# A change to a kernel

A Trainium2 kernel in Tile. Each change is traced through the code before it is run; then its result is given, and at the end why.

## The inputs

From the reference program:

~~~python
D_MODEL = 2048
BATCH = 1
SEQ = 512
DEPTH = 2
NORM_EPS = 1e-6
BLOCK = 128
LRU_WIDTH = 1024
LRU_BLOCKS = 8
LRU_BLOCK_DIM = LRU_WIDTH // LRU_BLOCKS
CONV_WIDTH = 4
LRU_C = 8.0
SWA_Q_HEADS = 16
SWA_KV_HEADS = 2
SWA_HEAD_DIM = 64
SWA_GROUP = SWA_Q_HEADS // SWA_KV_HEADS
SWA_WIDTH = SWA_Q_HEADS * SWA_HEAD_DIM
SWA_KV_WIDTH = SWA_KV_HEADS * SWA_HEAD_DIM
WINDOW = 128
EVEN_SPLITS = [LRU_WIDTH, LRU_WIDTH, SWA_WIDTH, SWA_KV_WIDTH, SWA_KV_WIDTH, SWA_WIDTH]
EVEN_IN = sum(EVEN_SPLITS)
EVEN_MIX = LRU_WIDTH + SWA_WIDTH
MLA_HEADS = 8
MLA_Q_RANK = 768
MLA_KV_RANK = 512
MLA_NOPE = 128
MLA_ROPE = 64
MLA_V = 128
MLA_WIDTH = MLA_HEADS * MLA_V
ROPE_THETA = 10000.0
DIFF_HEADS = 8
DIFF_QK = 64
DIFF_V = 2 * DIFF_QK
DIFF_QK_WIDTH = DIFF_HEADS * 2 * DIFF_QK
DIFF_WIDTH = DIFF_HEADS * DIFF_V
DIFF_LAYER_IDX = 1
DIFF_LAMBDA_INIT = 0.8 - 0.6 * math.exp(-0.3 * DIFF_LAYER_IDX)
ODD_IN = sum(ODD_SPLITS)
ODD_MIX = MLA_WIDTH + DIFF_WIDTH
~~~

The reference program's inputs, by name, type and shape:

~~~text
x: float32 [1, 512, 2048]
norm_gains: float32 [2, 2048]
final_norm_gain: float32 [2048]
l0_w_in: float32 [2048, 4352]
l0_conv_w: float32 [4, 1024]
l0_conv_b: float32 [1024]
l0_gate_x_w: float32 [8, 128, 128]
l0_gate_x_b: float32 [8, 128]
l0_gate_a_w: float32 [8, 128, 128]
l0_gate_a_b: float32 [8, 128]
l0_lru_lambda: float32 [1024]
l0_sinks: float32 [16]
l0_w_out: float32 [2048, 2048]
l1_w_in: float32 [2048, 6464]
l1_q_norm: float32 [768]
l1_w_uq: float32 [768, 1536]
l1_kv_norm: float32 [512]
l1_w_ukv: float32 [512, 2048]
l1_lambda_q1: float32 [64]
l1_lambda_k1: float32 [64]
l1_lambda_q2: float32 [64]
l1_lambda_k2: float32 [64]
l1_subln: float32 [128]
l1_w_out: float32 [2048, 2048]
~~~

## The kernel

This version passes the check below.

~~~python
import math
from contextlib import ExitStack
import numpy as np
import concourse.bass as bass
from concourse import mybir
from concourse._compat import with_exitstack
F32 = mybir.dt.float32
F32R = mybir.dt.float32r
AF = mybir.ActivationFunctionType
ALU = mybir.AluOpType
AX = mybir.AxisListType
P = 128
S = 512
D = 2048
KT = D // P
NB = S // P
EPS = 1e-6
NEG = -1e30
LAMBDA_INIT = 0.8 - 0.6 * math.exp(-0.3)
NSLOT = 76
DEBUG = False
MANUAL = {mybir.EngineType.PE, mybir.EngineType.Activation, mybir.EngineType.DVE}
C_G0, C_G1, C_GF = 0, 16, 32
C_CW = 48
C_CB = C_CW + 32
C_GXB = C_CB + 8
C_GAB = C_GXB + 8
C_LAM = C_GAB + 8
C_SINK = C_LAM + 8
C_QN = C_SINK + 16
C_KVN = C_QN + 6
C_SUB = C_KVN + 4
C_SGN = C_SUB + 1
C_DL = C_SGN + 1
NSM = C_DL + 256
class Interleave:
    def __init__(self):
        self.now = 0.0
        self.tasks = []
        self.n = 0
        self.busy = False
        self.forced = 0.0
        self.pace = 1.0
    def spawn(self, gen, delay=0.0):
        self.n += 1
        self.tasks.append((self.now + delay, self.n, gen))
    def _run(self, task):
        self.tasks.remove(task)
        try:
            d = next(task[2])
        except StopIteration:
            return
        self.tasks.append((self.now + d * self.pace, task[1], task[2]))
    def tick(self):
        if self.busy:
            return
        self.busy = True
        while True:
            ready = [t for t in self.tasks if t[0] <= self.now]
            if not ready:
                break
            self._run(min(ready, key=lambda t: t[:2]))
        self.busy = False
    def until(self, cond):
        while not cond():
            t = min(self.tasks, key=lambda t: t[:2])
            if t[0] > self.now:
                self.forced += t[0] - self.now
                self.now = t[0]
            self._run(t)
@with_exitstack
def trunk_kernel(ctx: ExitStack, tc, xT, w0, w0o, wg, w1, wuq, wuk, wuv, w1o, small, cst, outT):
    nc = tc.nc
    pe, act, dve, pool = nc.tensor, nc.scalar, nc.vector, nc.gpsimd
    cp = ctx.enter_context(tc.tile_pool(name="const", bufs=1))
    wp = ctx.enter_context(tc.tile_pool(name="wts", bufs=3))
    gp = ctx.enter_context(tc.tile_pool(name="gatew", bufs=2))
    bp = ctx.enter_context(tc.tile_pool(name="work", bufs=NSLOT))
    tp = ctx.enter_context(tc.tile_pool(name="tiny", bufs=24))
    ps = ctx.enter_context(tc.tile_pool(name="psum", bufs=2, space=bass.MemoryType.PSUM))
    E = mybir.EngineType
    if MANUAL:
        ctx.enter_context(tc.manual_schedule(engines=MANUAL))
    dp = ctx.enter_context(tc.tile_pool(name="scratch", bufs=1, space=bass.MemoryType.DRAM))
    il = Interleave()
    cnt = [0]
    def nm(s):
        cnt[0] += 1
        return f"{s}_{cnt[0]}"
    def wk(name, dt=F32):
        return bp.tile([P, S], dt, name=nm(name), tag="w")
    def tiny(n, name="t"):
        return tp.tile([P, n], F32, name=nm(name), tag="tiny")
    def bank(tag, name):
        return ps.tile([P, S], F32, name=nm(name), tag=tag, bufs=2)
    def mm(out, lhsT, rhs, start, stop):
        n = 1
        for d in rhs.shape[1:]:
            n *= d
        if rhs.dtype == F32R:
            il.now += n * 0.42e-3 if n >= 256 else 0.213
        else:
            il.now += n * 1.67e-3 + 0.005
        pe.matmul(out, lhsT, rhs, start=start, stop=stop, skip_group_check=True)
    def transpose(out, in_):
        il.now += 0.142
        pe.transpose(out, in_, ident)
    def high(dst, src):
        act.activation(dst, src, AF.Copy)
    def low(dst, src, h):
        dve.tensor_tensor(dst, src, h.bitcast(F32), ALU.subtract)
    def split(src, gain=None):
        h = wk("sh", F32R)
        l = wk("sl", F32R)
        if gain is None:
            high(h, src)
            low(l, src, h)
        else:
            act.activation(h, src, AF.Identity, scale=gain)
            dve.scalar_tensor_tensor(l, src, gain, h.bitcast(F32), ALU.mult, ALU.subtract)
        return h, l
    def mm3(out, wh, wl, x, start, stop):
        mm(out, wh, x[0], start, False)
        mm(out, wh, x[1], False, False)
        mm(out, wl, x[0], False, stop)
    pieces = []
    state = {"dma": 0, "split": 0}
    class Piece:
        def __init__(self, src, n, kept=False):
            self.src, self.n, self.kept = src, n, kept
            self.i = len(pieces)
            pieces.append(self)
        def load(self):
            self.raw = wp.tile([P, 1024], F32, name=nm("wr"), tag="wr")
            nc.sync.dma_start(self.raw[:, : self.n], self.src)
        def split(self):
            n = self.n
            if self.kept:
                self.parts = [split(self.raw[:, i : i + S]) for i in range(0, n, S)]
            else:
                h = wp.tile([P, 1024], F32R, name=nm("wh"), tag="wh")
                high(h[:, :n], self.raw[:, :n])
                l = wp.tile([P, 1024], F32R, name=nm("wl"), tag="wl")
                low(l[:, :n], self.raw[:, :n], h[:, :n])
                self.parts = [(h[:, i : i + S], l[:, i : i + S]) for i in range(0, n, S)]
            self.raw = None
        def ready(self):
            last = len(pieces) - 1
            while state["split"] <= min(self.i + 1, last):
                while state["dma"] <= min(state["split"] + 2, last):
                    pieces[state["dma"]].load()
                    state["dma"] += 1
                pieces[state["split"]].split()
                state["split"] += 1
        def get(self, off, n):
            h, l = self.parts[off // S]
            return h[:, off % S : off % S + n], l[:, off % S : off % S + n]
    jobs = []
    class Job:
        def __init__(self, parts, X, done, pre=None, norm=None, tag="mm", block=None, half=None):
            self.parts, self.X, self.done, self.pre, self.norm = parts, X, done, pre, norm
            self.tag, self.block, self.half = tag, block, half
            self.acc = None
            jobs.append(self)
        def step(self, j):
            pc, off, k = self.parts[j]
            pc.ready()
            il.until(lambda: self.X[k] is not None)
            x = self.X[k]
            out = self.acc
            start, stop = j == 0, j == len(self.parts) - 1
            if self.block is None:
                wh, wl = pc.get(off, P)
                if self.half is not None:
                    c = slice(256 * self.half, 256 * self.half + 256)
                    out, x = out[:, c], (x[0][:, c], x[1][:, c])
                mm3(out, wh, wl, x, start, stop)
            else:
                c = slice(self.block * P, (self.block + 1) * P)
                mm3(out, x[0][:, c], x[1][:, c], pc.get(off, S), start, stop)
            il.tick()
        def begin(self):
            if self.pre:
                self.pre()
            if self.acc is None:
                self.acc = bank(self.tag, "acc")
        def end(self):
            acc = self.acc
            if self.norm is None or self.norm.r is not None:
                self.done(acc)
            else:
                def wait():
                    while self.norm.r is None:
                        yield 0.5
                    self.done(acc)
                il.spawn(wait())
            il.tick()
        def run(self):
            self.begin()
            for j in range(len(self.parts)):
                self.step(j)
            self.end()
    def run_pair(a, b, n):
        m = len(a.parts) - n
        for j in (a, b):
            j.begin()
            for i in range(m):
                j.step(i)
        for j in (a, b):
            for i in range(m, m + n):
                j.step(i)
            j.end()
    def big_parts(wt, m, kept=False):
        parts = []
        for hf in range(2):
            pc = Piece(wt[m, hf], 1024, kept)
            parts += [(pc, j * P, hf * 8 + j) for j in range(8)]
        return parts
    def big_job(wt, m, X, done, pre=None, norm=None):
        return Job(big_parts(wt, m), X, done, pre, norm)
    def column_rstd(parts, n, rc, cols=None):
        cols = cols or range(NB)
        t = bank("pt", "rc")
        k = len(cols)
        for i, c in enumerate(cols):
            for j, s in enumerate(parts):
                mm(t[:, i : i + 1], s[:, c * P : (c + 1) * P], ones[:, 0:1], j == 0, j == len(parts) - 1)
        dve.tensor_scalar(rc, t[:, :k], 1.0 / n, EPS, ALU.mult, ALU.add)
        pool.tensor_tensor(rc, rc, nhalf[:, 0:1].to_broadcast([P, k]), ALU.pow)
    def broadcast(rc, k, out):
        rh = tp.tile([P, k], F32R, name=nm("rh"), tag="tinyr")
        rl = tp.tile([P, k], F32R, name=nm("rl"), tag="tinyr")
        dve.tensor_copy(rh, rc)
        low(rl, rc, rh)
        t = bank("pt", "rb")[:, : k * P]
        dgs = []
        for r in (rh, rl):
            dg = wk("dg", F32R)[:, : k * P]
            dve.tensor_tensor(dg.rearrange("p (b q) -> p b q", b=k),
                              ident.unsqueeze(1).to_broadcast([P, k, P]),
                              r.bitcast(F32).unsqueeze(2).to_broadcast([P, k, P]), ALU.mult)
            dgs.append(dg)
        yield 1.5
        mm(t, onesr, dgs[0], True, False)
        mm(t, onesr, dgs[1], False, True)
        out.append(t)
    class Norm:
        def __init__(self, n):
            self.acc, self.n, self.r = None, n, None
        def add(self, src):
            if self.acc is None:
                self.acc = wk("ss")
                act.activation(self.acc, src, AF.Square)
            else:
                sq = wk("sq")
                act.activation(sq, src, AF.Square)
                dve.tensor_tensor(self.acc, self.acc, sq, ALU.add)
        def finish(self):
            out = []
            self.col = cp.tile([P, NB], F32, name=nm("rcol"))
            column_rstd([self.acc], self.n, self.col)
            yield 2.0
            yield from broadcast(self.col, NB, out)
            yield 0.8
            r = wk("rstd")
            act.activation(r, out[0], AF.Copy)
            self.r = r
            self.acc = None
    sm = cp.tile([P, NSM], F32, name="sm")
    cc = cp.tile([P, 2 * P + 2 * P + S + 2 * S], F32, name="cc")
    ident = cc[:, 0:P]
    ones = cc[:, P : 2 * P]
    smask = cc[:, 2 * P : 4 * P]
    cmask = cc[:, 4 * P : 4 * P + S]
    cosT = cc[:, 4 * P + S : 4 * P + 2 * S]
    sinT = cc[:, 4 * P + 2 * S : 4 * P + 3 * S]
    nhalf = cp.tile([P, 1], F32, name="nhalf")
    pool.memset(nhalf, -0.5)
    onesr = cp.tile([P, P], F32R, name="onesr")
    g0 = cp.tile([P, KT], F32, name="g0")
    def col(c):
        return sm[:, c : c + 1]
    X0 = [None] * KT
    n0 = Norm(D)
    first = [bank("o", "acck"), bank("o", "accv")]
    W = {}
    def first_weights(m, q):
        raw = wk("fr")
        nc.sync.dma_start(raw, w0[m, q // 2][:, (q % 2) * S : (q % 2 + 1) * S])
        return raw
    pool.dma_start(g0, small[:, C_G0 : C_G0 + KT])
    xin = [None] * KT
    raws = {}
    def load_x(k):
        xin[k] = wk("xin")
        nc.sync.dma_start(xin[k], xT[k])
    raws[0, 0] = first_weights(0, 0)
    load_x(0)
    raws[1, 0] = first_weights(1, 0)
    for k in range(1, KT):
        if k % 4 == 3 and k < KT - 1:
            for m in range(2):
                raws[m, k // 4 + 1] = first_weights(m, k // 4 + 1)
        load_x(k)
    nc.sync.dma_start(sm, small)
    nc.sync.dma_start(cc, cst)
    def early(k):
        n0.add(xin[k])
        xin[k] = None
    for k in range(KT):
        if k % 4 == 0:
            W[0] = split(raws.pop((0, k // 4)))
        if k == 0:
            X0[k] = split(xin[k], g0[:, k : k + 1])
        if k % 4 == 0:
            W[1] = split(raws.pop((1, k // 4)))
        if k:
            X0[k] = split(xin[k], g0[:, k : k + 1])
        c = slice((k % 4) * P, (k % 4 + 1) * P)
        for m in range(2):
            mm3(first[m], W[m][0][:, c], W[m][1][:, c], X0[k], k == 0, k == KT - 1)
        if k >= 4 and k % 2 == 0:
            early(k // 2 - 2)
    W.clear()
    def first_norm():
        high(onesr, ones)
        for k in range(KT):
            if xin[k] is not None:
                n0.add(xin[k])
                xin[k] = None
                yield 0.75
        yield 1.0
        yield from keys_values()
    sp4 = cp.tile([P, 8], F32, name="sp4")
    nsink = cp.tile([P, 16], F32, name="nsink")
    lam = cp.tile([P, 1], F32, name="lam")
    subs = cp.tile([P, 1], F32, name="subs")
    def parameters():
        lam8 = sm[:, C_LAM : C_LAM + 8]
        na = tiny(8)
        dve.tensor_scalar(na, lam8, -1.0, None, ALU.mult)
        ab = tiny(8)
        dve.tensor_tensor(ab, na, lam8, ALU.max)
        ey = tiny(8)
        act.activation(ey, ab, AF.Exp, scale=-1.0)
        s1 = tiny(8)
        dve.tensor_scalar(s1, ey, 2.0, None, ALU.add)
        s2 = tiny(8)
        dve.reciprocal(s2, s1)
        sr = tiny(8)
        dve.tensor_tensor(sr, ey, s2, ALU.mult)
        sq2 = tiny(8)
        dve.tensor_tensor(sq2, sr, sr, ALU.mult)
        hp = tiny(8)
        dve.tensor_scalar(hp, sq2, 1.0 / 19.0, 1.0 / 17.0, ALU.mult, ALU.add)
        for j in (15, 13, 11, 9, 7, 5, 3, 1):
            dve.tensor_tensor(hp, hp, sq2, ALU.mult)
            dve.tensor_scalar(hp, hp, 1.0 / j, None, ALU.add)
        dve.tensor_tensor(hp, hp, sr, ALU.mult)
        relu = tiny(8)
        dve.tensor_scalar(relu, na, 0.0, None, ALU.max)
        dve.scalar_tensor_tensor(sp4, hp, 2.0, relu, ALU.mult, ALU.add)
        dve.tensor_scalar(sp4, sp4, 4.0, None, ALU.mult)
        dve.tensor_scalar(nsink, sm[:, C_SINK : C_SINK + 16], -1.0, None, ALU.mult)
        dl = cp.tile([P, 64], F32, name="dl")
        lame = []
        for j in range(2):
            acc = tiny(1)
            c = C_DL + 128 * j
            dve.tensor_tensor_reduce(dl, sm[:, c : c + 64], sm[:, c + 64 : c + 128], 1.0, 0.0, ALU.mult, ALU.add, acc)
            e = tiny(1)
            act.activation(e, acc, AF.Exp)
            lame.append(e)
        dve.scalar_tensor_tensor(lam, lame[0], LAMBDA_INIT, lame[1], ALU.add, ALU.subtract)
        dve.tensor_scalar(subs, col(C_SUB), 1.0 - LAMBDA_INIT, None, ALU.mult)
        yield 0
    def evac(acc, norm, name):
        assert norm.r is not None
        z = wk(name)
        dve.tensor_tensor(z, acc, norm.r, ALU.mult)
        return z
    def stacks(z):
        a, b = wk("qa", F32R), wk("qb", F32R)
        high(a[0:64], z[0:64])
        high(b[64:128], z[64:128])
        low(a[64:128], z[0:64], a[0:64])
        low(b[0:64], z[64:128], b[64:128])
        return a, b
    def stacked_scores(out, q, hh, qs, kh, kl, ks):
        r = slice(64 * hh, 64 * hh + 64)
        mm(out, q[:, qs], kh[:, ks], True, False)
        mm(out, q[r, qs], kl[r, ks], False, True)
    kh, kl, vs = [None] * 2, [None] * 2, [None] * 2
    def keys_values():
        yield from n0.finish()
        kz = evac(first[0], n0, "kz")
        vz = evac(first[1], n0, "vz")
        first.clear()
        yield 1.5
        t = bank("pt", "vt")
        for n in range(NB):
            transpose(t[:, n * P : (n + 1) * P], vz[:, n * P : (n + 1) * P])
        for g in range(2):
            r, q = slice(64 * g, 64 * g + 64), slice(64 - 64 * g, 128 - 64 * g)
            kh[g], kl[g] = wk("kh", F32R), wk("kl", F32R)
            high(kh[g][r], kz[r])
            high(kh[g][q], kz[r])
            low(kl[g][r], kz[r], kh[g][r])
            low(kl[g][q], kz[r], kh[g][r])
        yield 1.0
        t3 = t.rearrange("p (n f) -> p n f", n=NB)
        for g in range(2):
            v = wk("vs", F32R)
            v3 = v.rearrange("p (n f) -> p n f", n=NB)
            f = slice(64 * g, 64 * g + 64)
            high(v3[:, :, 0:64], t3[:, :, f])
            low(v3[:, :, 64:128], t3[:, :, f], v3[:, :, 0:64])
            vs[g] = v
    Y0 = [None] * 16
    hs, os_, zg = {}, {}, {}
    def lru(t, xp, gw):
        xc = wk("xc")
        cw = [col(C_CW + 8 * j + t) for j in range(4)]
        dve.tensor_scalar(xc, xp[:, 0:S], cw[0], col(C_CB + t), ALU.mult, ALU.add)
        for j in range(1, 4):
            dve.scalar_tensor_tensor(xc, xp[:, j : j + S], cw[j], xc, ALU.mult, ALU.add)
        yield 4.0
        gi, th = wk("gi"), wk("th")
        xs = split(xc)
        gh = gp.tile([P, 2 * P], F32R, name=nm("gh"), tag="gh", bufs=1)
        gl = gp.tile([P, 2 * P], F32R, name=nm("gl"), tag="gl", bufs=1)
        high(gh, gw)
        low(gl, gw, gh)
        yield 3.0
        for j, (dst, b) in enumerate(((gi, C_GXB), (th, C_GAB))):
            a = bank("sc", "ga")
            mm3(a, gh[:, j * P : (j + 1) * P], gl[:, j * P : (j + 1) * P], xs, True, True)
            act.activation(dst, a, AF.Sigmoid, bias=col(b + t))
        yield 2.0
        act.activation(th, th, AF.Tanh, scale=sp4[:, t : t + 1])
        dve.scalar_tensor_tensor(gi, gi, 2.0, xc, ALU.mult, ALU.mult)
        yield 1.0
        rec = wk("rec")
        dve.tensor_scalar(rec, th, 1.0, None, ALU.add)
        dve.reciprocal(rec, rec)
        sq = wk("sqt")
        act.activation(sq, th, AF.Sqrt)
        yield 3.0
        dve.tensor_tensor(sq, sq, rec, ALU.mult)
        dve.tensor_scalar(rec, rec, 2.0, -1.0, ALU.mult, ALU.add)
        dve.tensor_tensor(gi, gi, sq, ALU.mult)
        h = wk("h")
        dve.tensor_tensor_scan(h, rec, gi, 0.0, ALU.mult, ALU.add)
        hs[t] = h
    def swa(t, z):
        g = t // 4
        q = stacks(z)
        yield 3.5
        negm, den, prs = [], [], []
        for hh in range(2):
            negm.append(tiny(4, "negm"))
            den.append(tiny(4, "den"))
            prs.append([None, None])
        for half in range(2):
            for hh in range(2):
                hd = 2 * t + hh
                sc = bank("sc", "sc").rearrange("p (a b) -> p a b", a=2)
                pr = wk("pr").rearrange("p (a b) -> p a b", a=2)
                prs[hh][half] = pr
                for i in range(2):
                    n = 2 * half + i
                    k0 = max(n - 1, 0) * P
                    stacked_scores(sc[:, i], q[hh], hh, slice(n * P, (n + 1) * P), kh[g], kl[g], slice(k0, k0 + 2 * P))
                for i in range(2):
                    n = 2 * half + i
                    w, mk = (P, smask[:, P:]) if n == 0 else (2 * P, smask)
                    c = slice(n, n + 1)
                    dve.tensor_tensor_reduce(pr[:, i, :w], sc[:, i, :w], mk, -0.125, nsink[:, hd : hd + 1],
                                             ALU.add, ALU.min, negm[hh][:, c])
                    act.activation(pr[:, i, :w], pr[:, i, :w], AF.Exp, scale=-1.0,
                                   bias=negm[hh][:, c], accum_out=den[hh][:, c])
                yield 1.2
        for hh in range(2):
            es = tiny(4, "es")
            act.activation(es, negm[hh], AF.Exp, bias=col(C_SINK + 2 * t + hh))
            dve.tensor_tensor(den[hh], den[hh], es, ALU.add)
            dve.reciprocal(den[hh], den[hh])
            for n in range(NB):
                w = P if n == 0 else 2 * P
                pr = prs[hh][n // 2]
                dve.tensor_scalar(pr[:, n % 2, :w], pr[:, n % 2, :w], den[hh][:, n : n + 1], None, ALU.mult)
        yield 3.0
        def block(hh, n, cur):
            o = P if cur and n else 0
            return prs[hh][n // 2][:, n % 2, o : o + P]
        o0, o1 = bank("o", "o0"), bank("o", "o1")
        q0, q1 = (o.rearrange("p (h b q) -> p h b q", h=2, b=2) for o in (o0, o1))
        groups = [
            (0, [(0, 0, 1), (0, 1, 0), (1, 0, 1), (1, 1, 0)], [(o0, 0, S, True)]),
            (2, [(0, 2, 1), (0, 3, 0), (1, 2, 1), (1, 3, 0)], [(o1, 0, S, True)]),
            (1, [(0, 1, 1), (1, 1, 1), (0, 2, 0), (1, 2, 0)], [(q0[:, :, 1], 0, 256, False), (q1[:, :, 0], 256, 256, False)]),
            (3, [(0, 3, 1), (1, 3, 1)], [(q1[:, :, 1], 0, 256, False)]),
        ]
        pend = None
        def attend(j, ph, pl, outs):
            st = vs[g][:, j * P : (j + 1) * P]
            for o, c, n, first_ in outs:
                mm(o, st, ph[:, c : c + n], first_, False)
                mm(o, st, pl[:, c : c + n], False, True)
        for j, blks, outs in groups:
            pt = bank("pt", "pt")
            for i, b in enumerate(blks):
                transpose(pt[:, i * P : (i + 1) * P], block(*b))
            w = len(blks) * P
            ph, pl = wk("ph", F32R), wk("pl", F32R)
            high(ph[:, :w], pt[:, :w])
            low(pl[:, :w], pt[:, :w], ph[:, :w])
            yield 1.5
            if pend:
                attend(*pend)
            pend = (j, ph, pl, outs)
        yield 1.0
        attend(*pend)
        yield 1.0
        r = wk("so")
        A, B = slice(0, 64), slice(64, 128)
        for i, o in enumerate((o0, o1)):
            c = slice(256 * i, 256 * i + 256)
            act.activation(r[A, c], o[B, 0:256], AF.Copy)
            act.activation(r[B, c], o[A, 256:512], AF.Copy)
        yield 1.5
        for i, o in enumerate((o0, o1)):
            c = slice(256 * i, 256 * i + 256)
            dve.tensor_tensor(r[A, c], r[A, c], o[A, 0:256], ALU.add)
            dve.tensor_tensor(r[B, c], r[B, c], o[B, 256:512], ALU.add)
        os_[t] = r
    def gates0(t, za, zb):
        while t not in hs or t not in os_:
            yield 1.0
        act.activation(za, za, AF.Silu)
        act.activation(zb, zb, AF.Silu)
        yield 1.8
        dve.tensor_tensor(za, hs.pop(t), za, ALU.mult)
        dve.tensor_tensor(zb, os_.pop(t), zb, ALU.mult)
        Y0[2 * t] = za
        Y0[2 * t + 1] = zb
    def layer0_jobs(t):
        def x_done(acc):
            xp = gp.tile([P, S + 4], F32, name=nm("xp"), tag="xp", bufs=1)
            dve.memset(xp[:, 0:3], 0.0)
            dve.tensor_tensor(xp[:, 3 : 3 + S], acc, n0.r, ALU.mult)
            gw = gp.tile([P, 2 * P], F32, name=nm("gw"), tag="gw")
            pool.dma_start(gw, wg[t])
            il.spawn(lru(t, xp, gw), 0.5)
        def q_done(acc):
            il.spawn(swa(t, evac(acc, n0, "qz")), 1.0)
        zs = []
        def g_done(acc):
            zs.append(evac(acc, n0, "gz"))
            if len(zs) == 2:
                il.spawn(gates0(t, *zs), 1.0)
        big_job(w0, 2 + 4 * t, X0, x_done, None, n0)
        big_job(w0, 4 + 4 * t, X0, q_done, None, n0)
        big_job(w0, 3 + 4 * t, X0, g_done, None, n0)
        big_job(w0, 5 + 4 * t, X0, g_done, None, n0)
    il.spawn(first_norm())
    il.spawn(parameters(), 14.0)
    for t in range(8):
        layer0_jobs(t)
    class Output:
        def __init__(self, wt, Y, res, sink, count):
            self.Y, self.YS, self.res, self.xr = Y, [None] * 16, res, {}
            self.next = 0
            self.jobs = [big_job(wt, m, self.YS, self.done(m, sink), self.pre(m)) for m in range(count)]
        def split_next(self):
            k = self.next
            self.YS[k] = split(self.Y[k])
            self.Y[k] = None
            self.next += 1
        def splitter(self, upto, gap):
            while self.next < upto:
                while self.Y[self.next] is None:
                    yield 0.5
                self.split_next()
                yield gap
        def fetch(self, m):
            if m < 16 and m not in self.xr:
                self.xr[m] = wk("xr")
                pool.dma_start(self.xr[m], self.res[m])
        def pre(self, m):
            def f():
                if m == 0:
                    il.spawn(self.splitter(16, 0.65))
                self.fetch(m)
                self.fetch(m + 1)
            return f
        def done(self, m, sink):
            return lambda acc: sink(m, acc, self.xr.pop(m))
    x1d = dp.tile([16, P, S], F32, name="x1d")
    X1 = [None] * 16
    n1 = Norm(D)
    def sink0(m, acc, xr):
        dve.tensor_tensor(xr, acc, xr, ALU.add)
        pool.dma_start(x1d[m], xr)
        def post():
            X1[m] = split(xr, col(C_G1 + m))
            n1.add(xr)
            if m == 15:
                yield 1.5
                yield from n1.finish()
        il.spawn(post(), 0.8)
    O0 = Output(w0o, Y0, xT, sink0, 16)
    jobs[jobs.index(O0.jobs[0]) - 1].pre = lambda: il.spawn(O0.splitter(6, 1.3), 2.0)
    Y1 = [None] * 16
    def softmax_scores(sc, n, negm, sums, scale):
        nk = (n + 1) * P
        p = wk("p")
        dve.tensor_tensor_reduce(p[:, :nk], sc[:, :nk], cmask[:, S - nk :], -scale, 3e38, ALU.add, ALU.min, negm)
        act.activation(p[:, :nk], p[:, :nk], AF.Exp, scale=-1.0, bias=negm, accum_out=sums)
        return p
    def token_major(z, out):
        t = bank("pt", "vt")
        for n in range(NB):
            transpose(t[:, n * P : (n + 1) * P], z[:, n * P : (n + 1) * P])
        yield 0.8
        v = wk("v")
        act.activation(v, t, AF.Copy)
        out.append(v)
    def weighted(o, a, n, v):
        nk = (n + 1) * P
        pt = bank("pt", "pt")
        for b in range(n + 1):
            transpose(pt[:, b * P : (b + 1) * P], a[:, b * P : (b + 1) * P])
        aT = wk("aT")
        act.activation(aT[:, :nk], pt[:, :nk], AF.Copy)
        yield 1.5
        for b in range(n + 1):
            mm(o[:, n * P : (n + 1) * P], v[:, b * P : (b + 1) * P], aT[:, b * P : (b + 1) * P], b == 0, b == n)
    ods = {}
    junk = cp.tile([P, P], F32, name="junk")
    def diff(h, st):
        v = []
        yield from token_major(st["v"], v)
        v = v[0]
        yield 1.0
        q, kt, klow = st["q"], st["kh"], st["kl"]
        st.clear()
        o = bank("o", "do")
        ssq = tiny(NB, "ssq")
        def scores(n):
            nk = (n + 1) * P
            negm, sums, pp = tiny(2, "negm"), tiny(2, "sums"), []
            for c in range(2):
                sc = bank("sc", "sc")
                w = max(nk, 256)
                stacked_scores(sc[:, :w], q[c], c, slice(n * P, (n + 1) * P), kt[c], klow, slice(0, w))
                pp.append(softmax_scores(sc, n, negm[:, c : c + 1], sums[:, c : c + 1], 0.125))
            return pp, sums
        nxt = scores(0)
        yield 2.0
        for n in range(NB):
            (pp, sums), nk = nxt, (n + 1) * P
            if n < NB - 1:
                nxt = scores(n + 1)
            rr = tiny(2, "rr")
            dve.reciprocal(rr, sums)
            dve.tensor_tensor(rr[:, 1:2], rr[:, 1:2], lam, ALU.mult)
            dve.tensor_scalar(pp[1][:, :nk], pp[1][:, :nk], rr[:, 1:2], None, ALU.mult)
            dve.scalar_tensor_tensor(pp[0][:, :nk], pp[0][:, :nk], rr[:, 0:1], pp[1][:, :nk], ALU.mult, ALU.subtract)
            yield 3.0
            pt = bank("pt", "pt")
            for b in range(n + 1):
                transpose(pt[:, b * P : (b + 1) * P], pp[0][:, b * P : (b + 1) * P])
            aT = wk("aT")
            act.activation(aT[:, :nk], pt[:, :nk], AF.Copy)
            yield 1.5
            on = o[:, n * P : (n + 1) * P]
            for b in range(n + 1):
                mm(on, aT[:, b * P : (b + 1) * P], v[:, b * P : (b + 1) * P], b == 0, b == n)
            act.activation(junk, on, AF.Square, accum_out=ssq[:, n : n + 1])
        yield 1.0
        dve.tensor_scalar(ssq, ssq, 1.0 / P, EPS, ALU.mult, ALU.add)
        pool.tensor_tensor(ssq, ssq, nhalf[:, 0:1].to_broadcast([P, NB]), ALU.pow)
        yield 1.5
        osb = wk("osb")
        for n in range(NB):
            c = slice(n * P, (n + 1) * P)
            dve.tensor_scalar(osb[:, c], o[:, c], ssq[:, n : n + 1], None, ALU.mult)
        ods[h] = osb
    def diff_gate(h, z):
        while h not in ods:
            yield 1.0
        act.activation(z, z, AF.Silu)
        osb = ods.pop(h)
        t = bank("pt", "ot")
        for n in range(NB):
            transpose(t[:, n * P : (n + 1) * P], osb[:, n * P : (n + 1) * P])
        yield 1.2
        dve.scalar_tensor_tensor(z, z, subs, t, ALU.mult, ALU.mult)
        Y1[h] = z
    def diff_jobs(h):
        st = {}
        def q_done(acc):
            z = evac(acc, n1, "dq")
            def f():
                st["q"] = stacks(z)
                yield 0
            il.spawn(f(), 1.0)
        def k_done(acc):
            z = evac(acc, n1, "dk")
            def f():
                lo = wk("kl", F32R)
                a = [wk("kh", F32R), wk("kh", F32R)]
                for c in range(2):
                    r, s = slice(64 * c, 64 * c + 64), slice(64 - 64 * c, 128 - 64 * c)
                    high(a[c][r], z[r])
                    high(a[c][s], z[r])
                    low(lo[r], z[r], a[c][r])
                st["kh"], st["kl"] = a, lo
                yield 0
            il.spawn(f(), 1.0)
        def v_done(acc):
            st["v"] = evac(acc, n1, "dv")
            il.spawn(diff(h, st), 1.5)
        def g_done(acc):
            il.spawn(diff_gate(h, evac(acc, n1, "dg")), 1.0)
        big_job(w1, 4 * h, X1, q_done, None, n1)
        big_job(w1, 4 * h + 1, X1, k_done, None, n1)
        big_job(w1, 4 * h + 2, X1, v_done, None, n1)
        big_job(w1, 4 * h + 3, X1, g_done, None, n1)
    for h in range(8):
        diff_jobs(h)
    MG = [None] * 8
    def mla_gate_job(h):
        def done(acc):
            z = evac(acc, n1, "mg")
            def f():
                act.activation(z, z, AF.Silu)
                MG[h] = z
                yield 0
            il.spawn(f(), 1.0)
        big_job(w1, 32 + h, X1, done, None, n1)
    class Latent:
        def __init__(self, base, n, gcol):
            self.C, self.norm, self.n = [None] * n, Norm(n * P), n
            for j in range(n):
                big_job(w1, base + j, X1, self.done(j, gcol), None, n1)
        def done(self, j, gcol):
            def f(acc):
                z = evac(acc, n1, "cz")
                def g():
                    self.C[j] = split(z, col(gcol + j))
                    self.norm.add(z)
                    if j == self.n - 1:
                        yield 1.5
                        yield from self.norm.finish()
                    else:
                        yield 0
                il.spawn(g(), 1.0)
            return f
    KR = []
    def rope_key_done(acc):
        z = evac(acc, n1, "kr")
        def f():
            zs = wk("krs")
            for a, b in ((0, 32), (32, 0), (64, 96), (96, 64)):
                act.activation(zs[a : a + 32], z[b : b + 32], AF.Copy)
            yield 2.5
            dve.scalar_tensor_tensor(zs, zs, col(C_SGN), sinT, ALU.mult, ALU.mult)
            dve.tensor_tensor(z, z, cosT, ALU.mult)
            dve.tensor_tensor(z, z, zs, ALU.add)
            yield 1.5
            KR.extend(split(z))
        il.spawn(f(), 1.0)
    for h in range(5):
        mla_gate_job(h)
    LQ = Latent(45, 6, C_QN)
    LKV = Latent(41, 4, C_KVN)
    big_job(w1, 40, X1, rope_key_done, None, n1)
    for h in range(5, 8):
        mla_gate_job(h)
    qrs = {}
    VC = {}
    def value_jobs(g):
        pcs = [Piece(wuv[g, i], 1024) for i in range(2)]
        def done(n):
            def f(acc):
                v = wk("v")
                act.activation(v, acc, AF.Identity, scale=LKV.norm.col[:, n : n + 1])
                VC[g, n] = v
            return f
        for n in range(NB):
            Job([(pcs[k // 2], (k % 2) * S, k) for k in range(4)], LKV.C, done(n), None, LKV.norm, block=n)
    def rope_jobs(g):
        ab = []
        def done(acc):
            ab.append(evac(acc, LQ.norm, "ur"))
            if len(ab) == 2:
                il.spawn(f(*ab), 1.0)
        def f(a, b):
            ra, rb, t1, t2 = wk("ra"), wk("rb"), wk("rt"), wk("rt")
            dve.tensor_tensor(ra, a, cosT, ALU.mult)
            dve.tensor_tensor(t1, b, sinT, ALU.mult)
            dve.tensor_tensor(ra, ra, t1, ALU.subtract)
            yield 0.5
            dve.tensor_tensor(rb, b, cosT, ALU.mult)
            dve.tensor_tensor(t2, a, sinT, ALU.mult)
            dve.tensor_tensor(rb, rb, t2, ALU.add)
            for i in range(2):
                yield 1.0
                z = wk("qr")
                for j in range(2):
                    r = 32 * (2 * i + j)
                    act.activation(z[64 * j : 64 * j + 32], ra[r : r + 32], AF.Copy)
                    act.activation(z[64 * j + 32 : 64 * j + 64], rb[r : r + 32], AF.Copy)
                yield 3.0
                s = stacks(z)
                qrs[4 * g + 2 * i], qrs[4 * g + 2 * i + 1] = s
        for i in range(2):
            pc = Piece(wuq[8 + 2 * g + i][:, :768], 768)
            Job([(pc, j * P, j) for j in range(6)], LQ.C, done, None, LQ.norm)
    core = [0]
    def mla(h, st):
        while h not in qrs or not KR or "q" not in st or "k" not in st or h > core[0] + 1:
            yield 0.5
        q, k, qr = st["q"], st["k"], qrs.pop(h)
        st.clear()
        hh = h % 2
        r = slice(64 * hh, 64 * hh + 64)
        vc = slice((h % 4) * P, (h % 4 + 1) * P)
        v = [VC[h // 4, n] for n in range(NB)]
        if h % 4 == 3:
            for n in range(NB):
                del VC[h // 4, n]
        o = bank("o", "mo")
        def scores(n):
            w = max((n + 1) * P, 256)
            qs = slice(n * P, (n + 1) * P)
            sc = bank("sc", "sc")
            out = sc[:, :w]
            mm3(out, q[0][:, qs], q[1][:, qs], (k[0][:, :w], k[1][:, :w]), True, False)
            mm(out, qr[:, qs], KR[0][:, :w], False, False)
            mm(out, qr[r, qs], KR[1][r, :w], False, True)
            sums = tiny(1, "sums")
            return softmax_scores(sc, n, tiny(1, "negm"), sums, 192.0 ** -0.5), sums
        nxt = scores(0)
        yield 2.0
        for n in range(NB):
            (p, sums), nk = nxt, (n + 1) * P
            if n < NB - 1:
                nxt = scores(n + 1)
            dve.reciprocal(sums, sums)
            dve.tensor_scalar(p[:, :nk], p[:, :nk], sums, None, ALU.mult)
            yield 2.0
            pt = bank("pt", "pt")
            for b in range(n + 1):
                transpose(pt[:, b * P : (b + 1) * P], p[:, b * P : (b + 1) * P])
            aT = wk("aT")
            act.activation(aT[:, :nk], pt[:, :nk], AF.Copy)
            yield 1.5
            for b in range(n + 1):
                mm(o[:, n * P : (n + 1) * P], v[b][:, vc], aT[:, b * P : (b + 1) * P], b == 0, b == n)
        core[0] += 1
        yield 0.8
        dve.tensor_tensor(MG[h], o, MG[h], ALU.mult)
        Y1[8 + h] = MG[h]
    def mla_jobs(h, pk):
        st = {}
        def q_done(acc):
            z = evac(acc, LQ.norm, "qn")
            def f():
                st["q"] = split(z)
                yield 0
            il.spawn(f(), 1.0)
        def k_done(acc):
            z = evac(acc, LKV.norm, "kn")
            def f():
                st["k"] = split(z)
                yield 0
            il.spawn(f(), 1.0)
            il.spawn(mla(h, st), 2.5)
        pc = Piece(wuq[h][:, :768], 768)
        Job([(pc, j * P, j) for j in range(6)], LQ.C, q_done, None, LQ.norm)
        Job([(pk, (h % 2) * S + j * P, j) for j in range(4)], LKV.C, k_done, None, LKV.norm)
    for h in range(8):
        if h % 4 == 0:
            rope_jobs(h // 4)
            value_jobs(h // 4)
        if h % 2 == 0:
            pk = Piece(wuk[h // 2], 1024)
        mla_jobs(h, pk)
    X2 = [None] * 16
    n2 = Norm(D)
    TAIL = 3
    outs = {}
    def sink1(m, acc, xr):
        dve.tensor_tensor(xr, acc, xr, ALU.add)
        X2[m] = xr
        def post():
            n2.add(xr)
            yield 0
        il.spawn(post(), 0.8)
    O1 = Output(w1o, Y1, x1d, sink1, 16 - TAIL)
    def finish(half, parts):
        c = slice(256 * half, 256 * half + 256)
        rc = cp.tile([P, 2], F32, name=nm("rcf"))
        column_rstd(parts, D, rc, [2 * half, 2 * half + 1])
        yield 2.0
        out = []
        yield from broadcast(rc, 2, out)
        yield 0.5
        for m0, n in ((0, 4), (4, 4), (8, 4), (12, 2), (14, 2)):
            st = wp.tile([P, 1024], F32, name=nm("st"), tag="wr").rearrange("p (m t) -> p m t", m=4)
            for m in range(m0, m0 + n):
                dve.scalar_tensor_tensor(st[:, m - m0], X2[m][:, c], col(C_GF + m), out[0], ALU.mult, ALU.mult)
                yield 0.4
            nc.sync.dma_start(outT[m0 : m0 + n].rearrange("m p t -> p m t")[:, :, c], st[:, :n])
    def tail_done(m, half):
        c = slice(256 * half, 256 * half + 256)
        def f(acc):
            if half == 0:
                X2[m] = O1.xr.pop(m)
            x = X2[m][:, c]
            dve.tensor_tensor(x, acc[:, c], x, ALU.add)
            def post():
                sq = wk("sq")
                act.activation(sq[:, c], x, AF.Square)
                if m < 15:
                    dve.tensor_tensor(n2.acc[:, c], n2.acc[:, c], sq[:, c], ALU.add)
                    yield 0
                else:
                    yield 0.5
                    yield from finish(half, [n2.acc, sq])
            il.spawn(post(), 0.4)
        return f
    tails = []
    for i, m in enumerate(range(16 - TAIL, 16)):
        tails.append((m, big_parts(w1o, m, m < 15), "mm" if i < 2 else "o"))
    for half in range(2):
        for i, (m, parts, tag) in enumerate(tails):
            pre = (lambda m: (lambda: (O1.fetch(m), O1.fetch(m + 1))))(m) if half == 0 else None
            j = Job(parts, O1.YS, tail_done(m, half), pre, tag=tag, half=half)
            if half == 0:
                outs[m] = j
            else:
                def share(m=m, j=j):
                    j.acc = outs[m].acc
                j.pre = share
    skip = None
    for i, j in enumerate(jobs):
        if j is O1.jobs[0]:
            run_pair(j, jobs[i + 1], 3)
            skip = jobs[i + 1]
        elif j is not skip:
            j.run()
    il.until(lambda: not il.tasks)
    if DEBUG:
        print("forced", il.forced, "clock", il.now)
def _ranges(*spans):
    return np.concatenate([np.arange(a, b) for a, b in spans])
def _tiles0():
    q, k, v, g = 2048, 3072, 3200, 3328
    out = [_ranges((k, k + 128)), _ranges((v, v + 128))]
    for t in range(8):
        out.append(_ranges((t * 128, t * 128 + 128)))
        out.append(_ranges((1024 + t * 128, 1024 + t * 128 + 128)))
        out.append(_ranges((q + t * 128, q + t * 128 + 128)))
        out.append(_ranges((g + t * 128, g + t * 128 + 128)))
    return out
def _tiles1():
    cq, ckv, kr, mg, dq, dk, dv, dg = 0, 768, 1280, 1344, 2368, 3392, 4416, 5440
    out = []
    for h in range(8):
        for b in (dq, dk, dv, dg):
            out.append(_ranges((b + 128 * h, b + 128 * h + 128)))
    for h in range(8):
        out.append(_ranges((mg + 128 * h, mg + 128 * h + 128)))
    out.append(_ranges((kr, kr + 64), (kr, kr + 64)))
    for j in range(4):
        out.append(_ranges((ckv + 128 * j, ckv + 128 * j + 128)))
    for j in range(6):
        out.append(_ranges((cq + 128 * j, cq + 128 * j + 128)))
    return out
def _pack(w, tiles, rows=None):
    if rows is not None:
        w = w[rows]
    out = np.empty((len(tiles), w.shape[0] // 1024, 128, 1024), w.dtype)
    for i, c in enumerate(tiles):
        p = w[:, c].reshape(-1, 8, 128, 128).transpose(0, 2, 1, 3)
        out[i] = p.reshape(p.shape[0], 128, 1024)
    return out
def _pack_small(w, cols):
    p = w[:, cols].reshape(-1, 128, len(cols)).transpose(1, 0, 2)
    return p.reshape(128, -1)
def _constants():
    i = np.arange(128)
    ident = np.eye(128, dtype=np.float32)
    ones = np.ones((128, 128), np.float32)
    rel = i[:, None] + 128 - np.arange(256)[None, :]
    smask = np.where((rel >= 0) & (rel < 128), np.float32(0), np.float32(NEG))
    cmask = np.zeros((128, 512), np.float32)
    cmask[:, 384:] = np.where(i[None, :] <= i[:, None], np.float32(0), np.float32(NEG))
    freq = np.float32(10000.0) ** (-np.arange(32, dtype=np.float32) / np.float32(32))
    ang = freq[:, None] * np.arange(512, dtype=np.float32)[None, :]
    cos = np.tile(np.cos(ang.astype(np.float64)).astype(np.float32), (4, 1))
    sin = np.tile(np.sin(ang.astype(np.float64)).astype(np.float32), (4, 1))
    sgn = np.tile(np.repeat(np.array([-1, 1], np.float32), 32), 2)
    return np.ascontiguousarray(np.concatenate([ident, ones, smask, cmask, cos, sin], 1)), sgn
def kernel(x, norm_gains, final_norm_gain,
           l0_w_in, l0_conv_w, l0_conv_b, l0_gate_x_w, l0_gate_x_b, l0_gate_a_w, l0_gate_a_b,
           l0_lru_lambda, l0_sinks, l0_w_out,
           l1_w_in, l1_q_norm, l1_w_uq, l1_kv_norm, l1_w_ukv,
           l1_lambda_q1, l1_lambda_k1, l1_lambda_q2, l1_lambda_k2, l1_subln, l1_w_out):
    import concourse.bacc as _bacc
    import concourse.tile as _tile
    from concourse.bass_utils import run_bass_kernel_spmd as _run
    A = np.asarray
    x = A(x)
    xT = np.ascontiguousarray(x[0].T).reshape(16, 128, 512)
    plain = [np.arange(128 * m, 128 * m + 128) for m in range(16)]
    w0 = _pack(A(l0_w_in), _tiles0())
    rows0 = np.concatenate([_ranges((128 * t, 128 * t + 128), (1024 + 128 * t, 1152 + 128 * t)) for t in range(8)])
    w0o = _pack(A(l0_w_out), plain, rows0)
    wg = np.ascontiguousarray(np.concatenate([A(l0_gate_x_w), A(l0_gate_a_w)], axis=2))
    w1 = _pack(A(l1_w_in), _tiles1())
    rows1 = np.concatenate([np.arange(1024, 2048), np.arange(1024)])
    w1o = _pack(A(l1_w_out), plain, rows1)
    uq = A(l1_w_uq)
    wuq = np.zeros((12, 128, 1024), uq.dtype)
    for h in range(8):
        wuq[h, :, :768] = _pack_small(uq, np.arange(192 * h, 192 * h + 128))
    for g in range(2):
        for i in range(2):
            cols = _ranges(*[(192 * h + 128 + 32 * i, 192 * h + 160 + 32 * i) for h in range(4 * g, 4 * g + 4)])
            wuq[8 + 2 * g + i, :, :768] = _pack_small(uq, cols)
    ukv = A(l1_w_ukv)
    wuk = np.stack([
        np.concatenate([_pack_small(ukv, np.arange(256 * h, 256 * h + 128)) for h in (2 * i, 2 * i + 1)], 1)
        for i in range(4)])
    wuv = np.stack([
        _pack_small(ukv, _ranges(*[(256 * h + 128, 256 * h + 256) for h in range(4 * g, 4 * g + 4)]))
        .reshape(128, 2, 1024).transpose(1, 0, 2) for g in range(2)])
    cst, sgn = _constants()
    def cols(v):
        return A(v).reshape(-1, 128).T
    def rep(v):
        return np.broadcast_to(A(v)[None, :], (128, A(v).shape[0]))
    small = np.ascontiguousarray(np.concatenate([
        cols(A(norm_gains)[0]), cols(A(norm_gains)[1]), cols(final_norm_gain),
        *[cols(A(l0_conv_w)[j]) for j in range(4)], cols(l0_conv_b),
        A(l0_gate_x_b).T, A(l0_gate_a_b).T, cols(l0_lru_lambda), rep(l0_sinks),
        cols(l1_q_norm), cols(l1_kv_norm), cols(l1_subln), sgn[:, None],
        rep(l1_lambda_q1), rep(l1_lambda_k1), rep(l1_lambda_q2), rep(l1_lambda_k2)], axis=1))
    arrays = {"xT": xT, "w0": w0, "w0o": w0o, "wg": wg, "w1": w1, "wuq": wuq, "wuk": wuk, "wuv": wuv, "w1o": w1o,
              "small": small, "cst": cst}
    arrays = {k: np.ascontiguousarray(v) for k, v in arrays.items()}
    nc = _bacc.Bacc("TRN2", target_bir_lowering=False, num_devices=1)
    args = [nc.dram_tensor("in_" + k, v.shape, mybir.dt.from_np(v.dtype), kind="ExternalInput").ap()
            for k, v in arrays.items()]
    out = nc.dram_tensor("outT", (16, 128, 512), F32, kind="ExternalOutput").ap()
    with _tile.TileContext(nc) as tc:
        trunk_kernel(tc, *args, out)
    r = _run(nc, [{"in_" + k: v for k, v in arrays.items()}], core_ids=[0])
    o = r.results[0]["outT"].reshape(2048, 512)
    return np.ascontiguousarray(o.T).reshape(1, 512, 2048)
~~~

## The check

Each version is built for the chip and then run in the instruction-level simulator with its race detector on. The run must end, and the outputs must be finite and agree with the reference within bounds. A version can fail by a data race, a semaphore race, a deadlock, NaN or inf, wrong values, a read of memory that it has not written, or a refusal by the build. The simulator fills memory that was never written with NaN and refuses most reads of bytes that still belong to an earlier tile. Tile gives a tile its slot at its first write; tiles of one tag take their slots in the order in which the code first writes them, while other ready work may be reordered; a deadlock over slots is found when the kernel is built.

## Change 1, to the kernel above

~~~diff
--- before.py
+++ after.py
@@ -19,6 +19,10 @@
 LAMBDA_INIT = 0.8 - 0.6 * math.exp(-0.3)
 NSLOT = 76
 DEBUG = False
+AHEAD = 2
+PRE = 8
+SWAY = 2.0
+O1GAP = 5.0
 MANUAL = {mybir.EngineType.PE, mybir.EngineType.Activation, mybir.EngineType.DVE}
 C_G0, C_G1, C_GF = 0, 16, 32
 C_CW = 48
@@ -146,7 +150,7 @@
             self.raw = None
         def ready(self):
             last = len(pieces) - 1
-            while state["split"] <= min(self.i + 1, last):
+            while state["split"] <= min(self.i + AHEAD, last):
                 while state["dma"] <= min(state["split"] + 2, last):
                     pieces[state["dma"]].load()
                     state["dma"] += 1
@@ -479,7 +483,7 @@
                                              ALU.add, ALU.min, negm[hh][:, c])
                     act.activation(pr[:, i, :w], pr[:, i, :w], AF.Exp, scale=-1.0,
                                    bias=negm[hh][:, c], accum_out=den[hh][:, c])
-                yield 1.2
+                yield SWAY
         for hh in range(2):
             es = tiny(4, "es")
             act.activation(es, negm[hh], AF.Exp, bias=col(C_SINK + 2 * t + hh))
@@ -587,10 +591,10 @@
             if m < 16 and m not in self.xr:
                 self.xr[m] = wk("xr")
                 pool.dma_start(self.xr[m], self.res[m])
-        def pre(self, m):
+        def pre(self, m, gap=0.65):
             def f():
-                if m == 0:
-                    il.spawn(self.splitter(16, 0.65))
+                if m == 0 and self.res is xT:
+                    il.spawn(self.splitter(16, gap))
                 self.fetch(m)
                 self.fetch(m + 1)
             return f
@@ -610,7 +614,7 @@
                 yield from n1.finish()
         il.spawn(post(), 0.8)
     O0 = Output(w0o, Y0, xT, sink0, 16)
-    jobs[jobs.index(O0.jobs[0]) - 1].pre = lambda: il.spawn(O0.splitter(6, 1.3), 2.0)
+    jobs[jobs.index(O0.jobs[0]) - 1].pre = lambda: il.spawn(O0.splitter(PRE, 0.9), 1.0)
     Y1 = [None] * 16
     def softmax_scores(sc, n, negm, sums, scale):
         nk = (n + 1) * P
@@ -882,6 +886,7 @@
         pc = Piece(wuq[h][:, :768], 768)
         Job([(pc, j * P, j) for j in range(6)], LQ.C, q_done, None, LQ.norm)
         Job([(pk, (h % 2) * S + j * P, j) for j in range(4)], LKV.C, k_done, None, LKV.norm)
+    mla0 = len(jobs)
     for h in range(8):
         if h % 4 == 0:
             rope_jobs(h // 4)
@@ -889,6 +894,7 @@
         if h % 2 == 0:
             pk = Piece(wuk[h // 2], 1024)
         mla_jobs(h, pk)
+    mla0 = jobs[mla0]
     X2 = [None] * 16
     n2 = Norm(D)
     TAIL = 3
@@ -933,6 +939,7 @@
                     yield from finish(half, [n2.acc, sq])
             il.spawn(post(), 0.4)
         return f
+    mla0.pre = lambda: il.spawn(O1.splitter(16, O1GAP))
     tails = []
     for i, m in enumerate(range(16 - TAIL, 16)):
         tails.append((m, big_parts(w1o, m, m < 15), "mm" if i < 2 else "o"))
~~~

### Trace

**Step 1. Hunks in order.**
- Constants `AHEAD = 2`, `PRE = 8`, `SWAY = 2.0`, `O1GAP = 5.0`: names only.
- `Piece.ready`: split bound goes from `self.i + 1` to `self.i + AHEAD`. Touches tags `wr`, `wh`, `wl` of pool `wts` (`bufs=3`).
- `swa`: the yield after each score half goes from 1.2 to 2.0. Touches emission order only.
- `Output.pre`: the splitter at m == 0 is spawned only when `self.res is xT`, so only for O0.
- O0 early splitter: upto 8, gap 0.9, delay 1.0.
- `mla0 = len(jobs)`, then `mla0 = jobs[mla0]`: names the first job of `rope_jobs(0)`.
- `mla0.pre` spawns `O1.splitter(16, O1GAP)`: slots of tag `w`, list `O1.YS`.

**Step 2. The look-ahead in a plain job.** A big job uses pieces i, then i+1, eight steps each. At the first step of piece i, `while state["split"] <= min(self.i + AHEAD, last)` splits i+2. With three `wh` slots, i+2 takes the slot of i-1. If i-1 has had its last matmul emitted, the slot frees without help from later instructions. So a sequential walk is safe, with the rule: when piece i is first touched, piece i-1 must already be finished. Before the change the rule was looser: piece i+1 took the slot of i-2. The places to test are those where pieces are revisited: `run_pair`, `value_jobs`, the shared `pk`, and the tails.

**Step 3. The raw loads.** The inner loop loads to `split + 2`. The raw tile of piece j+2 is requested before piece j is split, so raws j, j+1, j+2 fill three `wr` slots, and the slot wanted is that of j-1, already split. This closes for any AHEAD, since the inner bound follows `state["split"]`.

**Step 4. `value_jobs(0)`.** Pieces are created in this order from `rope_jobs(0)`: R0, R1 (wuq[8], wuq[9]), V0, V1 (wuv[0,0], wuv[0,1]), then K0 (`pk`), Q0, Q1, K1. Number them r, r+1, r+2, r+3, r+4, r+5, r+6, r+7. The four value jobs each have parts `[(pcs[k // 2], (k % 2) * S, k) for k in range(4)]`, so each reads V0, V0, V1, V1.

Job n=0, step 0: V0.ready splits up to r+4 = K0. K0 takes the slot of R1 (r+1), whose matmuls are all emitted. Fine.

Job n=0, step 2: V1.ready splits up to r+5 = Q0. Q0 takes the slot of r+2 = V0. Can V0 be released there? Jobs n=1, 2 and 3 read V0 in their steps 0 and 1, all emitted later. So `high(h[:, :n], ...)` for Q0 on ScalarE must wait until the V0 matmuls of job n=3 are done.

**Step 5. Can TensorE reach job n=3 without ScalarE?** `MANUAL` holds PE, Activation and DVE to the order in the code, and the Trainium skill (the PSUM page) calls the ScalarE queue strict FIFO. The accumulators come from `bank(self.tag, "acc")` with tag `mm` and `bufs=2`. Job n=0 and n=1 take the two banks. Job n=2 needs the bank of job n=0, which is released by `act.activation(v, acc, AF.Identity, ...)` in `done(0)`. That ACTIVATE is emitted at the end of job n=0, after the high of Q0 from step 2 of the same job (a wait task for the norm only puts it later).

The cycle: high(Q0) waits for V0's readers in job n=3; those are behind job n=2 on TensorE; job n=2 waits for the evacuation of job n=0; that evacuation sits behind high(Q0) on ScalarE. No timing enters. With the old bound V1.ready stopped at K0, so the cycle was absent.

**Step 6. The shared `pk`.** Job order is Q0, K0, Q1, K0 again. At Q0.ready (r+5), pieces up to r+7 = K1 are split, and K1 takes the slot of r+4 = K0, still to be read by the key jobs of heads 0 and 1. Their banks depend on `evac` on VectorE, which comes behind `low` of K1 on VectorE, which waits for high(K1). Between Q0's first step and head 1's key job three more `mm` banks are taken, so a reuse of a bank evacuated after the low is unavoidable. A second cycle of the same kind.

**Step 7. `run_pair` on O0's first two jobs, met earlier in the code.** Pieces A0, A1, B0, B1, C0. Job a runs 13 steps, then b runs 13, then a's last 3 read A1. At b's step 0, B0.ready now splits C0 into A1's slot. Is YS[15] already split then? A step is 3 × 0.215 = 0.645. Counting in steps from the end of the last q job, `swa(7)` wakes at 2, 8, 12, 16, 21, 24, 27, 30, 33, 35, 37 and 40, where it sets `os_[7]`; job a starts at 32. `gates0(7)` polls, sees it about 40 or 41, yields 1.8 (3 steps), and sets Y0[15] about 43 or 44. The splitter handles 14 first, then needs 0.65, which is about two steps, so YS[15] comes about 46. Step 0 of b follows step 45. So high(C0) is most likely emitted before split(YS[15]) on ScalarE, while a's step 15 needs that split and holds A1: a cycle too. The count is close by a step or two, but the fault of step 5 does not need it.

Under the old bound C0 was split at b's step 8, well after YS[15].

**Step 8. The remaining hunks.** `mla0.pre` is a lambda that reads `O1` when run; O1 exists by the time jobs run. Its splitter polls `Y[self.next] is None` until `diff_gate` (Y1[0] to Y1[7]) or `mla` (Y1[8] to Y1[15]) sets Y1, and `split_next` leaves YS in order. O1's first job waits through `il.until`, which runs the splitter even with gap 5.0. This holds more `w` slots during the MLA part: each tile of Y1 that is split early is replaced by a pair, so one more of 76 for each. Whether that overfills cannot be totalled readily, and such a fault would also be a deadlock over slots. `self.res is xT` is true for O0 and false for O1 (`x1d`), as intended.

**Step 9. Weighing.** The slot cycle at V0 is certain on every schedule; the pk cycle follows the same pattern; the `run_pair` cycle is likely and earlier. All are deadlocks over `wh`/`wl` slots, which the build should find. No wrong value can come first, since the program never completes.

Verdict before the run: it deadlocks (chance of passing: 3 in 100).

### Result

The version deadlocked.

~~~text
DeadlockException: Deadlock detected!
Tile wh_1809_9694 (needed by I-9695, InstActivation from kernel.py::113) is waiting for a slot of tag 'wh' of pool 'wts' (bufs=3); all of that tag's slots are held by wh_1788_9612, wh_1795_9644, wh_1802_9675.
Tile wr_1827_9779 (needed by I-9780, InstDMACopy from kernel.py::139) is waiting for a slot of tag 'wr' of pool 'wts' (bufs=3); all of that tag's slots are held by wr_1794_9642, wr_1801_9673, wr_1808_9692.
Tile acc_1817_9733 (needed by I-9734, InstMatmult from kernel.py::108) is waiting for a slot of tag 'mm' of pool 'psum' (bufs=2); all of that tag's slots are held by acc_1800_9672, acc_1812_9709.
If the tiles on a line above must be live at the same time, raise bufs= for their tag or give some of them another tag.
  line 1068, in kernel: with _tile.TileContext(nc) as tc:
~~~

## Trying a fix

Step 5 found this: wh_1809 is Q0, and its holders wh_1788, wh_1795 and wh_1802 are V0, V1 and K0; acc_1817 is job n=2, behind acc_1800 and acc_1812. AHEAD = 2 needs a gate on pieces still unread, because four buffers scarcely fit.

~~~diff
--- before.py
+++ after.py
@@ -134,4 +134,5 @@
             self.src, self.n, self.kept = src, n, kept
             self.i = len(pieces)
+            self.left = 0
             pieces.append(self)
         def load(self):
@@ -152,4 +153,7 @@
             last = len(pieces) - 1
             while state["split"] <= min(self.i + AHEAD, last):
+                live = sum(p.left > 0 for p in pieces[: state["split"]] if not p.kept)
+                if state["split"] > self.i + 1 and live > 2:
+                    break
                 while state["dma"] <= min(state["split"] + 2, last):
                     pieces[state["dma"]].load()
@@ -167,4 +171,6 @@
             self.acc = None
             jobs.append(self)
+            for part in parts:
+                part[0].left += 1
         def step(self, j):
             pc, off, k = self.parts[j]
@@ -183,4 +189,5 @@
                 c = slice(self.block * P, (self.block + 1) * P)
                 mm3(out, x[0][:, c], x[1][:, c], pc.get(off, S), start, stop)
+            pc.left -= 1
             il.tick()
         def begin(self):
~~~

The extra split is emitted only when at most two unkept pieces have reads left, so a third slot needs no later matmul. Splits up to i + 1 meet the same live pieces as before the change. Q0 waits for V0's last read, and the gate also covers pk and run_pair. Plain jobs keep two pieces ahead. The remaining risk is the 76 slots of tag w while O1.YS fills early, which the first deadlock may have hidden. Chance of passing: 79 in 100.

The patched version passed the check.

The pass confirms that the gate removes the `wh` cycle and that tag `w`, the named risk, fills no slots into a deadlock; no chip ran it. It cures the fault for the check: an extra split is emitted only when a third slot is free of coming reads. It gives up part of the look-ahead at `value_jobs`, the shared `pk` and `run_pair`. Those last two were not tested alone, nor was a fourth buffer.

## Why change 1 failed

The deciding rule is that a prefetch may be emitted, ahead of instructions kept in order, only if the slot it waits for needs no read that itself waits for instructions placed behind the prefetch. It comes from the three `wh` slots, the order that `MANUAL` keeps and the check's statement on Tile. Before the change `self.i + 1` protected these lines: V1's look-ahead stopped at the shared `pk` piece, which fitted beside V0 and V1.

On a chip. The build stops while the instructions are being ordered, so no program exists and nothing reaches a chip.

The trace in hindsight. The trace's forecast was right, and steps 4 and 5 decided it; their piece and bank counts hold. Step 7 is false: "`run_pair` on O0's first two jobs, met earlier in the code". The code says `if j is O1.jobs[0]`, so the pair is O1's, met after the MLA jobs; its count around `swa(7)` and YS[15] concerns nothing that runs that way. Step 9 repeats it with "likely and earlier", and repeats the cycle of step 6. Transferred to O1, C0 would still want a slot at b's step 0 while A1, B0 and B1 have reads left. B0's slot frees after eight steps of b, so a cycle there needs an instruction of another task, such as `mla(7)`, that stands on TensorE before B0's last read and waits for ScalarE work behind `high` of C0 or for VectorE work behind `low` of C0. That was not run alone. Step 6 says that "K1 takes the slot of r+4 = K0". A waiting tile can take any slot of its tag that is released, and Q0's frees after its six steps, before head 1's key job, so that bank cycle does not follow as counted. The patched version holds both splits back while three pieces have reads left. Step 8 left the `w` total open; the pass shows that it brings no deadlock here.

To carry over. When a change deepens a prefetch over a slot ring whose instruction order is fixed, find every tile that later jobs read again and check that some slot comes free without a read that the prefetch itself would hold back. Also check which job object a special path such as `run_pair` is really guarded by.
